# A change to a kernel

A Trainium2 kernel in Tile for eight cores. Each change is traced through the code before it is run; then its result is given, and at the end why.

## The reference

~~~python
import math
import jax, jax.numpy as jnp
from jax import lax
import numpy as np
D_MODEL = 2048
BATCH = 1
SEQ = 512
DEPTH = 1
SGU_WIDTH = D_MODEL // 2
SGU_CHUNK = 128
SGU_GROUPS = 8
SGU_GROUP_DIM = SGU_WIDTH // SGU_GROUPS
HY_WIDTH = D_MODEL // 2
HY_ORDER = 2
HY_SHORT = 3
HY_EMB = 33
HY_BANDS = (HY_EMB - 1) // 2
HY_FILTER_HIDDEN = 64
HY_DIRS = 2
HY_DECAY_TARGET = 1e-2
HY_FAST_DECAY = 0.3
HY_SLOW_DECAY = 1.5
HY_FILTER_INIT_SCALE = 0.05
N_BRANCHES = 2
D_FF = 4 * D_MODEL
IN_WIDTH = 2 * SGU_WIDTH + (HY_ORDER + 1) * HY_WIDTH + N_BRANCHES * D_MODEL
N_MOD = 6
DEEPNORM_ALPHA = (2.0 * DEPTH) ** 0.25
DEEPNORM_BETA = (8.0 * DEPTH) ** -0.25
LN_EPS = 1e-5
kernel_name = "hybrid_gmlp_hyena_deepnorm_adaln_block"
def layer_norm(x, g, b):
    xf = x.astype(jnp.float32)
    mu = jnp.mean(xf, axis=-1, keepdims=True)
    var = jnp.mean(jnp.square(xf - mu), axis=-1, keepdims=True)
    y = (xf - mu) * lax.rsqrt(var + LN_EPS) * g.astype(jnp.float32) + b.astype(jnp.float32)
    return y.astype(x.dtype)
def spatial_gating(u, v, ln_g, ln_b, w_s, b_s):
    bsz, s, _ = v.shape
    n_chunks = s // SGU_CHUNK
    vn = layer_norm(v, ln_g, ln_b).reshape(bsz, n_chunks, SGU_CHUNK, SGU_GROUPS, SGU_GROUP_DIM)
    mixed = jnp.einsum('gqp,bnpgc->bnqgc', w_s, vn) + b_s.T[None, None, :, :, None]
    return u * mixed.reshape(bsz, s, SGU_WIDTH)
def short_conv(z, w, b):
    s = z.shape[1]
    pad = HY_SHORT // 2
    zp = jnp.pad(z, ((0, 0), (pad, HY_SHORT - 1 - pad), (0, 0)))
    return sum(w[j] * zp[:, j:j + s] for j in range(HY_SHORT)) + b
def hyena_filters(L, w1, b1, w2, b2, freq, w3):
    f32 = jnp.float32
    t = jnp.linspace(0.0, 1.0, L, dtype=f32)[:, None]
    omega = 2.0 * math.pi * jnp.arange(L, dtype=f32)[:, None] / L
    bands = jnp.linspace(1e-4, HY_BANDS - 1, HY_BANDS, dtype=f32)[None, :]
    feats = jnp.concatenate([t, jnp.cos(bands * omega), -jnp.sin(bands * omega)], axis=-1)
    fr = freq.astype(f32)
    h = jnp.sin(fr * (feats @ w1.astype(f32) + b1.astype(f32)))
    h = jnp.sin(fr * (h @ w2.astype(f32) + b2.astype(f32)))
    h = h @ w3.astype(f32)
    min_decay = math.log(HY_DECAY_TARGET) / HY_SLOW_DECAY
    max_decay = math.log(HY_DECAY_TARGET) / HY_FAST_DECAY
    deltas = jnp.abs(jnp.linspace(min_decay, max_decay, HY_WIDTH, dtype=f32))
    window = jnp.exp(-t * deltas)
    return h.reshape(L, HY_DIRS, HY_ORDER, HY_WIDTH) * window[:, None, None, :]
def two_sided_spectrum(h_fwd, h_bwd):
    L, ch = h_fwd.shape
    k = jnp.concatenate([h_fwd.at[0].add(h_bwd[0]), jnp.zeros((1, ch), h_fwd.dtype), h_bwd[:0:-1]], axis=0)
    return jnp.fft.rfft(k, axis=0)
def fft_long_conv(u, k_spec, skip):
    L = u.shape[1]
    uf = u.astype(jnp.float32)
    y = jnp.fft.irfft(jnp.fft.rfft(uf, n=2 * L, axis=1) * k_spec[None], n=2 * L, axis=1)[:, :L]
    return (y + uf * skip.astype(jnp.float32)).astype(u.dtype)
def hyena(z, conv_w, conv_b, w1, b1, w2, b2, freq, w3, skip):
    z = short_conv(z, conv_w, conv_b)
    v, x1, x2 = jnp.split(z, HY_ORDER + 1, axis=-1)
    filt = hyena_filters(z.shape[1], w1, b1, w2, b2, freq, w3)
    y = v
    for n, gate in enumerate((x1, x2)):
        k_spec = two_sided_spectrum(filt[:, 0, n], filt[:, 1, n])
        y = gate * fft_long_conv(y, k_spec, skip[n])
    return y
def setup_float32(seed: int = 0) -> dict:
    key = jax.random.key(0)
    keys = iter(jax.random.split(key, 40))
    D = D_MODEL
    L = DEPTH
    def nrm(shape, scale):
        return jax.random.normal(next(keys), shape, jnp.float32) * scale
    return {
        "x": nrm((BATCH, SEQ, D), 1.0),
        "c": nrm((BATCH, D), 1.0),
        "w_ada": nrm((L, D, N_MOD * D), 0.5 * D ** -0.5),
        "b_ada": nrm((L, N_MOD * D), 0.02),
        "w_in": nrm((L, D, IN_WIDTH), D ** -0.5),
        "b_in": nrm((L, IN_WIDTH), 0.02),
        "sgu_ln_g": 1.0 + nrm((L, SGU_WIDTH), 0.05),
        "sgu_ln_b": nrm((L, SGU_WIDTH), 0.02),
        "sgu_w": nrm((L, SGU_GROUPS, SGU_CHUNK, SGU_CHUNK), SGU_CHUNK ** -0.5),
        "sgu_b": 1.0 + nrm((L, SGU_GROUPS, SGU_CHUNK), 0.1),
        "hy_conv_w": nrm((L, HY_SHORT, (HY_ORDER + 1) * HY_WIDTH), HY_SHORT ** -0.5),
        "hy_conv_b": nrm((L, (HY_ORDER + 1) * HY_WIDTH), 0.02),
        "hy_w1": nrm((L, HY_EMB, HY_FILTER_HIDDEN), HY_EMB ** -0.5),
        "hy_b1": nrm((L, HY_FILTER_HIDDEN), 0.1),
        "hy_w2": nrm((L, HY_FILTER_HIDDEN, HY_FILTER_HIDDEN), HY_FILTER_HIDDEN ** -0.5),
        "hy_b2": nrm((L, HY_FILTER_HIDDEN), 0.1),
        "hy_freq": 1.0 + nrm((L, HY_FILTER_HIDDEN), 0.1),
        "hy_w3": nrm((L, HY_FILTER_HIDDEN, HY_DIRS * HY_ORDER * HY_WIDTH), HY_FILTER_INIT_SCALE * HY_FILTER_HIDDEN ** -0.5),
        "hy_skip": nrm((L, HY_ORDER, HY_WIDTH), 0.5),
        "w_branch_a": nrm((L, SGU_WIDTH, D), DEEPNORM_BETA * SGU_WIDTH ** -0.5),
        "w_branch_b": nrm((L, HY_WIDTH, D), DEEPNORM_BETA * HY_WIDTH ** -0.5),
        "w_o": nrm((L, D, D), DEEPNORM_BETA * D ** -0.5),
        "b_o": nrm((L, D), 0.02),
        "ln1_g": 1.0 + nrm((L, D), 0.05),
        "ln1_b": nrm((L, D), 0.02),
        "w_m1": nrm((L, D, D_FF), DEEPNORM_BETA * D ** -0.5),
        "b_m1": nrm((L, D_FF), 0.02),
        "w_m2": nrm((L, D_FF, D), DEEPNORM_BETA * D_FF ** -0.5),
        "b_m2": nrm((L, D), 0.02),
        "ln2_g": 1.0 + nrm((L, D), 0.05),
        "ln2_b": nrm((L, D), 0.02),
    }
def reference_float32(x, c, w_ada, b_ada, w_in, b_in, sgu_ln_g, sgu_ln_b, sgu_w, sgu_b,
              hy_conv_w, hy_conv_b, hy_w1, hy_b1, hy_w2, hy_b2, hy_freq, hy_w3, hy_skip,
              w_branch_a, w_branch_b, w_o, b_o, ln1_g, ln1_b,
              w_m1, b_m1, w_m2, b_m2, ln2_g, ln2_b):
    split_pts = [SGU_WIDTH, 2 * SGU_WIDTH, 2 * SGU_WIDTH + (HY_ORDER + 1) * HY_WIDTH]
    cond = jax.nn.silu(c)
    for l in range(DEPTH):
        mod = (cond @ w_ada[l] + b_ada[l])[:, None, :]
        sh1, sc1, g1, sh2, sc2, g2 = jnp.split(mod, N_MOD, axis=-1)
        h = x * (1.0 + sc1) + sh1
        z = h @ w_in[l] + b_in[l]
        z_u, z_v, z_h, z_g = jnp.split(z, split_pts, axis=-1)
        y_a = spatial_gating(jax.nn.gelu(z_u, approximate=False), jax.nn.gelu(z_v, approximate=False),
                             sgu_ln_g[l], sgu_ln_b[l], sgu_w[l], sgu_b[l]) @ w_branch_a[l]
        y_b = hyena(z_h, hy_conv_w[l], hy_conv_b[l], hy_w1[l], hy_b1[l], hy_w2[l], hy_b2[l],
                    hy_freq[l], hy_w3[l], hy_skip[l]) @ w_branch_b[l]
        gate_a, gate_b = jnp.split(jax.nn.sigmoid(z_g), N_BRANCHES, axis=-1)
        mix = (gate_a * y_a + gate_b * y_b) @ w_o[l] + b_o[l]
        x = layer_norm(DEEPNORM_ALPHA * x + g1 * mix, ln1_g[l], ln1_b[l])
        h = x * (1.0 + sc2) + sh2
        f = jnp.square(jax.nn.relu(h @ w_m1[l] + b_m1[l])) @ w_m2[l] + b_m2[l]
        x = layer_norm(DEEPNORM_ALPHA * x + g2 * f, ln2_g[l], ln2_b[l])
    return x
_drawn_inputs = setup_float32
def setup_float32(seed=0):
    import zlib
    import numpy as np
    out = dict(_drawn_inputs(seed))
    spreads = {}
    factors = {'b_ada': 7.731,
     'b_in': 8.0,
     'sgu_ln_g': 64.0,
     'sgu_ln_b': 200.0,
     'sgu_b': 64.0,
     'hy_conv_w': 2.674,
     'hy_conv_b': 8.0,
     'hy_w1': 4.505,
     'hy_b1': 8.0,
     'hy_w2': 3.888,
     'hy_b2': 8.0,
     'hy_freq': 8.0,
     'hy_w3': 3.717,
     'hy_skip': 2.926,
     'b_o': 45.618,
     'ln1_b': 2.839,
     'b_m1': 8.0,
     'b_m2': 8.0,
     'ln2_b': 2.772}
    for name, (base, spread) in spreads.items():
        noise = np.random.default_rng([zlib.crc32(name.encode()), seed]).standard_normal(out[name].shape)
        drawn = base * np.exp(spread * noise) if base else spread * noise
        out[name] = __import__('jax').numpy.asarray(drawn.astype(out[name].dtype))
    for name, factor in factors.items():
        out[name] = (out[name] * factor).astype(out[name].dtype)
    return out
def setup_inputs():
    return {k: jnp.asarray(v).astype(jnp.bfloat16) for k, v in setup_float32(0).items()}
def reference(**inputs):
    out = reference_float32(**{k: v.astype(jnp.float32) for k, v in inputs.items()})
    return jax.tree.map(lambda v: v.astype(jnp.bfloat16), out)
~~~

## The kernel

This version passes the check below. Parts that the changes do not touch are left out, as marked.

~~~python
import math
from contextlib import contextmanager
import ml_dtypes
import numpy as np
import concourse.bass as bass
import concourse.tile as tile
from concourse import mybir
BF = mybir.dt.bfloat16
F32 = mybir.dt.float32
ACT = mybir.ActivationFunctionType
ALU = mybir.AluOpType
AX = mybir.AxisListType
GROUPS = [list(range(8))]
AXES = ("core_a", "core_b", "hbm")
L = 512
ALPHA = 2.0 ** 0.25
EPS = 1e-5
MAGIC = 1.5 * 2.0 ** 23
def input_shard_spec():
    return {
        "x": (None, AXES, None),
        "c": (None, AXES),
# ... lines 23 to 39 left out
def _split3(a):
    a = a.astype(np.float32)
    hi = a.astype(ml_dtypes.bfloat16)
    r = a - hi.astype(np.float32)
    mid = r.astype(ml_dtypes.bfloat16)
    lo = (r - mid.astype(np.float32)).astype(ml_dtypes.bfloat16)
    return hi, mid, lo
def _tiles(m):
    return np.ascontiguousarray(m.reshape(-1, 128, m.shape[1]).transpose(1, 0, 2))
# ... lines 49 to 75 left out
def kernel(tc, ins, outs):
    nc = tc.nc
    class Ordered:
        def __init__(self, eng, names):
            self.eng, self.names = eng, names
        def __getattr__(self, n):
            f = getattr(self.eng, n)
            if n not in self.names:
                return f
            return lambda *a, **k: tc.keep_in_program_order(f(*a, **k))
# ... lines 86 to 90 left out
    K = {n: nc.inline_tensor(a, name="const_" + n) for n, a in _constants().items()}
    I = {n: a for n, a in ins.items()}
    out = outs[0]
    dma = Ordered(nc.sync, ("dma_start",)).dma_start
    with tc.sbuf_pool(name="sb", bufs=1) as sb, tc.psum_pool(name="ps", bufs=1) as pp:
        def T(shape, dt=F32, name=None, tag=None):
            return sb.tile(list(shape), dt, name=name, tag=tag or name)
        def acc(name):
            return pp.tile([128, 512], F32, name=name, tag="acc", bufs=3)
        def ch(name):
            return pp.tile([128, 512], F32, name=name, tag="ch", bufs=3)
        turn = [0]
        def any_acc(name):
            turn[0] += 1
            return (acc, ch)[turn[0] % 2](name)
        def sm(name, shape=(128, 512), dt=F32):
            return pp.tile(list(shape), dt, name=name, tag="sm", bufs=2)
        def pinned(ins):
            seen = nc.cur_bb.bb.instructions
            at = next(i for i in range(len(seen) - 1, -1, -1) if seen[i] is ins)
            prev = next((i for i in reversed(seen[:at]) if i.engine == ins.engine), None)
            if prev is not None:
                tc.add_manual_dep(ins, prev.name, mybir.DependencyInfo(mybir.DependencyClass.NoSync, mybir.DependencyReason.DATA),
                                  reason="program order")
        @contextmanager
        def block(outs_, n, name):
            with tc.collective(replica_groups=GROUPS, shared_outs=outs_, sems=n, stream=name) as cc:
                for sig in cc.barrier_signals:
                    pinned(sig)
                yield cc
        def send(cc, i, dst, src, sync, pat, form="repeat"):
            inc = cc.remote_dma_broadcast_einops(dst, src, remote_sem=cc.sems[i], **{form: pat})
            pinned(cc.last_trigger.ins)
            cc.wait_inc(cc.sems[i], inc, acquire=[sync])
        def xchg(dst, src, pat, name):
            with block([dst], 1, name) as cc:
                send(cc, 0, dst, src, cc.shared_outs[0], pat)
# ... lines 128 to 132 left out
        def load_wada1(i):
            dma(out=wada1[:, :, i * 1024:(i + 1) * 1024], in_=wav[:, :, i * 1024:(i + 1) * 1024])
# ... lines 135 to 138 left out
        dma(out=xt[:, 0:1024], in_=I["x"][0][:, 0:1024])
# ... lines 140 to 161 left out
        KS = [2 * r + j for j in range(2) for r in range(8)]
        def load_win(k):
            dma(out=win[:, k], in_=w5[k * 128:(k + 1) * 128, :, bass.ds(pid * 128, 128)])
        load_win(0)
        dma(out=xt[:, 1024:2048], in_=I["x"][0][:, 1024:2048])
        w3 = T([64, 4, 128], BF, "w3", tag="a1")
        wind = T([128, 4, 128], BF, "wind", tag="a2")
        skr = T([1, 2, 128], BF, "skr")
        ct = T([128, 16384], BF, "ct")
        xall = rt[:, 8192:16384].rearrange("p (j r f) -> p j r f", r=8, j=2)
        xk = rt[:, 8192:16384].rearrange("p (j r k t) -> p j k r t", r=8, j=2, k=8)
        def xf(k):
            return ct[:, k * 512:(k + 1) * 512]
        wo = ct[:, 8192:12288].rearrange("p (k c) -> p k c", c=256)
        gt = ct[:, 12288:14336].rearrange("p (n a c) -> p n a c", n=4, c=128)
        spec = ct[:, 14336:16384].rearrange("p (k i o c) -> p k i o c", k=4, i=2, o=2)
        et = T([128, 16384], BF, "et")
        kdft = et[:, 0:2048].rearrange("p (i a n f) -> p i a n f", i=2, a=2, n=2)
        fdft = et[:, 4096:6144].rearrange("p (i n f) -> p i n f", i=2, n=2)
        idft = et[:, 6144:8192].rearrange("p (i n f) -> p i n f", i=2, n=4)
        yall = [et[:, 0:4096].rearrange("p (r f) -> p r f", r=8), et[:, 8192:12288].rearrange("p (r f) -> p r f", r=8)]
        wba = et[:, 12288:14336].rearrange("p (k c) -> p k c", c=256)
        wbb = et[:, 14336:16384].rearrange("p (k c) -> p k c", c=256)
        xto = T([128, 2, 512], BF, "xto")
        pxt = [sm(f"pxt{j}", (128, 512), BF) for j in range(2)]
        def transpose_x(j):
            for k in range(8):
                pe.transpose(pxt[j][:, k * 64:(k + 1) * 64], xt[:, (8 * j + k) * 128:(8 * j + k + 1) * 128], eye[0:64, 0:64])
        ones = T([128, 128], BF, "ones")
        v.memset(ones[:], 1.0)
        onesf = T([1, 128], F32, "onesf")
        v.memset(onesf[:], 1.0)
        pc = pp.tile([128, 2], BF, name="pc", tag="ch", bufs=3)
        pe.transpose(pc[:, 0:2], crow[:], eye[0:2, 0:2])
        csil = T([128, 2], BF, "csil")
        s.activation(csil[:], pc[:, 0:2], ACT.Silu)
        transpose_x(0)
        v.tensor_copy(xto[:, 0, :], pxt[0][:])
        mods = T([128, 96], F32, "mods")
        fb = T([64, 3], F32, "fb")
        h1 = T([64, 512], F32, "h1", tag="q4")
        w2 = T([64, 64], F32, "w2")
        def sin_layer(p_in, b, nm):
            y = T([64, 512], F32, "sy" + nm, tag=f"q{b}")
            v.tensor_scalar(y[:], p_in, fb[:, 2:3], fb[:, b:b + 1], ALU.mult, ALU.add)
            n = T([64, 512], F32, "sn" + nm, tag="q2")
            v.tensor_scalar(n[:], y[:], MAGIC, MAGIC, ALU.add, ALU.subtract)
            v.tensor_tensor(y[:], y[:], n[:], ALU.subtract)
            return y
        def first_layer():
            pr0 = pp.tile([128, 4], BF, name="pr0", tag="ch", bufs=3)
            pe.transpose(pr0[0:64, 0:3], rowsf[:], eye[0:3, 0:3])
            col0 = T([64, 3], F32, "col0")
            v.tensor_copy(col0[:], pr0[0:64, 0:3])
            v.tensor_scalar(fb[:, 2:3], col0[:, 2:3], 1.0 / (2 * math.pi), None, ALU.mult)
            v.tensor_scalar(fb[:, 0:2], col0[:, 0:2], fb[:, 2:3], None, ALU.mult)
            p1 = acc("p1")
            for i in range(3):
                pe.matmul(p1[0:64, :], w1[:], feats[:, i, :], start=(i == 0), stop=(i == 2))
            y1 = sin_layer(p1[0:64, :], 0, "1")
            y1s.append(y1)
            v.tensor_copy(w2[:], w2r[:])
        p2 = acc("p2")
        y1s = []
        def second_layer():
            s.activation(h1[:], y1s[0][:], ACT.Sin, scale=6.283185)
            pe.matmul(p2[0:64, :], w2[:], h1[:], start=True, stop=True)
        def modpart(lo, hi, wsl, nm, p=None):
            n = hi - lo
            pm = p or any_acc("pm" + nm)
            for q in range(n):
                for j in range(2):
                    pe.matmul(pm[:, q:q + 1], wsl(j, q), csil[:, j:j + 1], start=(j == 0), stop=(j == 1))
            part = T([128, n], F32, "mpart" + nm)
            s.copy(part[:], pm[:, 0:n])
            return part
        def modsum(al, lo, hi):
            v.tensor_reduce(mods[:, lo:hi], al.rearrange("p r f -> p f r"), AX.X, ALU.add)
            v.tensor_tensor(mods[:, lo:hi], mods[:, lo:hi], badc[:, lo:hi], ALU.add)
        pb = sm("pb", (128, 96), BF)
        badc = T([128, 96], F32, "badc")
        def bias():
            pe.transpose(pb[:], badar[:], eye[0:96, 0:96])
            v.tensor_copy(badc[:], pb[:])
        def mpiece(h, nm, p=None):
            return modpart(0, 16, lambda j, q: wada1[:, j, (q // 8 * 16 + 8 * h + q % 8) * 128:(q // 8 * 16 + 8 * h + q % 8 + 1) * 128], nm, p=p)
        mv = mods[:, 0:32].rearrange("p (s h k) -> p h s k", s=2, h=2)
        bav = badc[:, 0:32].rearrange("p (s h k) -> p h s k", s=2, h=2)
        sc1p = T([128, 16], F32, "sc1p")
        def modsum1(h, al):
            v.tensor_reduce(mv[:, h], al[:].rearrange("p r (s k) -> p s k r", s=2), AX.X, ALU.add)
            v.tensor_tensor(mv[:, h], mv[:, h], bav[:, h], ALU.add)
            v.tensor_scalar(sc1p[:, 8 * h:8 * h + 8], mods[:, 16 + 8 * h:24 + 8 * h], 1.0, None, ALU.add)
        def modulate(k):
            v.tensor_scalar(xf(k).rearrange("p (r t) -> p r t", r=8), xk[:, k // 8, k % 8], sc1p[:, k:k + 1], mods[:, k:k + 1], ALU.mult, ALU.add)
        mpa = mpiece(0, "a")
        v.tensor_copy(win[0:1, 1, 0, 0:1], mpa[0:1, 0:1])
        bias()
        first_layer()
        transpose_x(1)
        s.copy(xto[:, 1, :], pxt[1][:])
        small = []
        small.append(lambda: dma(out=rowsa[0:5, :], in_=bv[0:5120].rearrange("(g c) -> g c", c=1024)[:, bass.ds(pid * 128, 128)]))
        for t in range(3):
            small.append(lambda t=t: dma(out=rowsa[9 + 3 * t:12 + 3 * t, :],
                         in_=I["hy_conv_w"][0, t, :].rearrange("(g c) -> g c", c=1024)[:, bass.ds(pid * 128, 128)]))
        small.append(lambda: dma(out=rowsa[18:21, :], in_=I["hy_conv_b"][0, :].rearrange("(g c) -> g c", c=1024)[:, bass.ds(pid * 128, 128)]))
        vbr = T([1, 128], BF, "vbr")
        small.append(lambda: dma(out=vbr[:], in_=bv[1024:2048][bass.ds(pid * 128, 128)].unsqueeze(0)))
        sgw = T([128, 128], BF, "sgw")
        small.append(lambda: dma(out=sgw[:], in_=I["sgu_w"][0, 0]))
        lbrb = T([1, 128], BF, "lbrb")
        small.append(lambda: dma(out=lbrb[:], in_=I["sgu_ln_b"][:, :]))
        sbrb = T([1, 128], BF, "sbrb")
        small.append(lambda: dma(out=sbrb[:], in_=I["sgu_b"][0]))
        for g in range(2):
            small.append(lambda g=g: dma(out=rowsa[5 + 2 * g:7 + 2 * g, :],
                         in_=bv[5120 + 2048 * g:7168 + 2048 * g][bass.ds(pid * 256, 256)].rearrange("(a b) -> a b", b=128)))
        small.append(lambda: dma(out=rowsb[0:1, :], in_=I["sgu_ln_g"][:, :]))
        small.append(lambda: dma(out=rowsb[1:3, :], in_=I["b_o"][0, :].rearrange("(a b) -> a b", b=128)))
        for j, n in ((24, "ln1_g"), (26, "ln1_b")):
            small.append(lambda j=j, n=n: dma(out=rowsb[j - 21:j - 19, :], in_=I[n][0, bass.ds(pid * 256, 256)].rearrange("(a b) -> a b", b=128)))
        small.append(lambda: dma(out=rowsb[7:15, :], in_=I["b_m1"][0, :].rearrange("(a b) -> a b", b=128)))
        for k in range(1, 16):
            load_win(k)
# ... lines 287 to 289 left out
            elif k == 9:
                dma(out=w3[:], in_=I["hy_w3"][0].rearrange("h (g c) -> h g c", c=1024)[:, :, bass.ds(pid * 128, 128)])
                dma(out=wind[:], in_=K["win"][bass.ds(pid, 1), :, :, :].rearrange("o p n c -> (o p) n c"))
                dma(out=skr[:], in_=I["hy_skip"][:, :, :])
            elif k == 11:
# ... lines 295 to 297 left out
        for g in range(2):
            for q in range(2):
                dma(out=wgt[:, g, 8 * q:8 * q + 8, :], in_=w4[:, g, 8 * q:8 * q + 8, bass.ds(pid * 256, 256)])
                if small:
                    small.pop(0)()
# ... lines 303 to 308 left out
        dma(out=lrow[0:16, :], in_=I["ln1_g"][0, :].rearrange("(a b) -> a b", b=128))
        dma(out=lrow[16:32, :], in_=I["ln1_b"][0, :].rearrange("(a b) -> a b", b=128))
        dma(out=wba, in_=I["w_branch_a"][0].rearrange("(k p) c -> p k c", p=128))
        dma(out=wbb, in_=I["w_branch_b"][0].rearrange("(k p) c -> p k c", p=128))
        wada2 = rt[:].rearrange("p (b j c) -> p b j c", b=4, j=2)
        wm1 = rt[:].rearrange("p (b k c) -> p b k c", b=4, k=16)
        l2r = T([128, 3, 256], BF, "l2r")
        def load_ada(a, z):
            for i in range(a, z):
                dma(out=wada2[:, i], in_=wav[:, :, 4096 + i * 2048:6144 + i * 2048])
        load_ada(0, 2)
        def load_late():
            load_ada(3, 4)
            dma(out=wo, in_=I["w_o"][0].rearrange("(k p) c -> p k c", p=128))
            for j, n in enumerate(("ln2_g", "ln2_b", "b_m2")):
                dma(out=l2r[:, j, :], in_=I[n][:, :].to_broadcast([128, 256]))
        w3p = T([64, 2, 2, 128], BF, "w3p", tag="a3")
        def w3_sums():
            v.tensor_tensor(w3p[:, 0], w3[:, 0:2], w3[:, 2:4], ALU.add)
            v.tensor_tensor(w3p[:, 1], w3[:, 0:2], w3[:, 2:4], ALU.subtract)
        def filt(n):
            p = (acc if n == 2 else sm)(f"pg{n}")
            pe.matmul(p[:], h2f[:, n * 128:(n + 1) * 128], w3p[:].rearrange("h a b c -> h (a b c)"), start=True, stop=True)
            v.tensor_tensor(gt[:, n], p[:].rearrange("p (a c) -> p a c", c=128),
                            wind[:, n, :].unsqueeze(1).to_broadcast([128, 4, 128]), ALU.mult)
            if n == 0:
                v.scalar_tensor_tensor(gt[0:1, 0, 0:2, :], skr[:], 1.0 / 512.0, gt[0:1, 0, 0:2, :], ALU.mult, ALU.add)
        pacc = {g: (ch if g > 1 else acc)(f"pin{g}") for g in range(5)}
        def inproj(k):
            for g in (2, 3, 4, 0):
                pe.matmul(pacc[g][:], win[:, k, g, :], xf(k), start=(k == 0), stop=(k == 15))
            for n in range(4):
                pe.matmul(pacc[1][:, n * 128:(n + 1) * 128], xf(k)[:, n * 128:(n + 1) * 128], win[:, k, 1, :],
                          start=(k == 0 and n == 0), stop=False, skip_group_check=True)
        def spectrum(kt):
            ps = [sm(f"psp{kt}{a}") for a in range(2)]
            for a in range(2):
                for ri in range(2):
                    for n in range(2):
                        pe.matmul(ps[a][:, ri * 256:(ri + 1) * 256], kdft[:, ri, a, n, kt * 128:(kt + 1) * 128],
                                  gt[:, 2 * a + n, 2 * ri:2 * ri + 2, :].rearrange("p a c -> p (a c)"), start=(n == 0), stop=(n == 1))
            se = T([128, 512], F32, f"se{kt}", tag="q3")
            s.copy(se[:], ps[0][:])
            for a, op in ((0, ALU.add), (1, ALU.subtract)):
                v.tensor_tensor(spec[:, kt + 2 * a].rearrange("p a b c -> p (a b c)"), se[:], ps[1][:], op)
        mal = [T([128, 8, 16], F32, f"mal1{h}") for h in range(2)]
        xown = T([128, 8, 2, 64], BF, "xown", tag="st1")
        with block([mal[0][:], mal[1][:], xall, xown[:]], 5, "in") as cc:
            send(cc, 0, mal[0][:], mpa[:], mal[0][:], "R p f -> S p R f")
            send(cc, 1, xall[:, 0], xto[:, 0, :], xall[:, 0], "R p f -> S p R f")
            modsum1(0, mal[0])
            for k in range(8):
                modulate(k)
            inproj(0)
            second_layer()
            y2 = sin_layer(p2[0:64, :], 1, "2")
            for k in range(1, 4):
                inproj(k)
            mpb1 = mpiece(1, "b1", sm("pmb1"))
            h2f = T([64, 512], BF, "h2f", tag="a4")
            s.activation(h2f[:], y2[:], ACT.Sin, scale=6.283185)
            send(cc, 2, mal[1][:], mpb1[:], mal[1][:], "R p f -> S p R f")
            send(cc, 3, xall[:, 1], xto[:, 1, :], xall[:, 1], "R p f -> S p R f")
            send(cc, 4, xown[:].rearrange("p r j t -> p r (j t)"),
                 xto[:].rearrange("p h (s q) -> p (h s) q", s=4), xown[:].rearrange("p r j t -> p r (j t)"),
                 "R p S f -> S p R f", "rearrange")
            for k in range(4, 8):
                inproj(k)
            modsum1(1, mal[1])
            for k in range(8, 16):
                modulate(k)
        for i in range(8, 16):
            inproj(i)
            if i == 10:
                w3_sums()
# ... lines 384 to 392 left out
            if i == 11:
                wsT = T([128, 128], BF, "wsT")
                pwt = sm("pwt", (128, 128), BF)
                pe.transpose(pwt[:], sgw[:], eye[:])
                v.tensor_copy(wsT[:], pwt[:])
            if i == 12:
                prs = sm("prs")
                pe.matmul(prs[0:1, 0:128], ones[:, 0:1], wsT[:], start=True, stop=True)
                rsr = T([1, 128], F32, "rsr", tag="vsq")
                v.tensor_copy(rsr[:], prs[0:1, 0:128])
# ... lines 403 to 423 left out
        def conv_a(g):
            s.activation(zps[g][:, 1:513], pacc[2 + g][:], ACT.Identity, bias=cola[:, 2 + g:3 + g])
            s.activation(c0s[g][:], zps[g][:, 0:512], ACT.Identity, bias=cola[:, 18 + g:19 + g], scale=cola[:, 9 + g:10 + g])
        def conv_v(g):
            zp, c0 = zps[g], c0s[g]
            v.scalar_tensor_tensor(c0[:], zp[:, 1:513], cola[:, 12 + g:13 + g], c0[:], ALU.mult, ALU.add)
            v.scalar_tensor_tensor(zc[:, g, :], zp[:, 2:514], cola[:, 15 + g:16 + g], c0[:], ALU.mult, ALU.add)
        ut = T([128, 4, 128], BF, "ut0", tag="b0")
        x1t = T([128, 4, 128], BF, "x1t", tag="b1")
        def fold(src):
            eo = T([128, 2, 256], BF, f"eo{src}", tag=("b2", "b3")[src])
            v.tensor_tensor(eo[:, 0, :], zc[:, src, 0:256], zc[:, src, 511:255:-1], ALU.add)
            v.tensor_tensor(eo[:, 1, :], zc[:, src, 0:256], zc[:, src, 511:255:-1], ALU.subtract)
            return eo
        def tok_major(src, dst, eo):
            p = sm(f"pzt{src}", (128, 512), BF)
            for n in range(4):
                pe.transpose(p[:, n * 128:(n + 1) * 128], eo[:, n // 2, n % 2 * 128:n % 2 * 128 + 128], eye[:])
            v.tensor_copy(dst[:].rearrange("p n c -> p (n c)"), p[:])
        gates = [[T([128, 512], BF, f"gate{g}{j}") for j in range(2)] for g in range(2)]
        pgt = []
        def gate_steps():
            for g in range(2):
                for j in range(2):
                    p = acc(f"pgt{g}{j}")
                    for k in range(16):
                        pe.matmul(p[:], wgt[:, g, k, j * 128:(j + 1) * 128], xf(k), start=(k == 0), stop=(k == 15))
                        if k == 15:
                            s.activation(gates[g][j][:], p[:], ACT.Sigmoid, bias=cola[:, 5 + 2 * g + j:6 + 2 * g + j])
                        yield
        steps = gate_steps()
        def fill(n):
            for _ in range(n):
                next(steps, None)
# ... lines 458 to 467 left out
        uT = T([128, 512], BF, "uT", tag="a0")
        vg = T([128, 4, 128], F32, "vg", tag="q5")
        vst = T([128, 8], F32, "vst")
        vsq = T([128, 128], F32, "vsq")
        for n in range(4):
            s.activation(vg[:, n, :], pacc[1][:, n * 128:(n + 1) * 128], ACT.Gelu, accum_out=vst[:, n:n + 1])
        s.activation(uT[:], pacc[0][:], ACT.Gelu, bias=cola[:, 0:1])
        for n in range(4):
            s.activation(vsq[:], vg[:, n, :], ACT.Square, accum_out=vst[:, 4 + n:5 + n])
        s.copy(wada2[0:1, 2, 0, 0:1], vst[0:1, 0:1])
        load_ada(2, 3)
        vsa = T([128, 8, 8], F32, "vsa")
        with block([vsa[:], yall[0], yall[1]], 3, "y") as cc:
            send(cc, 0, vsa[:], vst[:], vsa[:], "R p f -> S p R f")
            yfs = [T([128, 4, 128], BF, f"yf{i}", tag=("b3", "a1")[i]) for i in range(2)]
            def forward(o, u):
                pf = [ch(f"pf{o}{i}") for i in range(2)]
                for i in range(2):
                    for kt in range(4):
                        for n in range(2):
                            pe.matmul(pf[i][:, kt * 128:(kt + 1) * 128], fdft[:, i, n, kt * 128:(kt + 1) * 128], u[:, 2 * i + n, :],
                                      start=(n == 0), stop=(n == 1))
                return pf
            def product(o, pf):
                uc = pf[0][:].rearrange("p (k c) -> p k c", c=128)
                us = pf[1][:].rearrange("p (k c) -> p k c", c=128)
                kr = spec[:, :, 0, o, :]
                ki = spec[:, :, 1, o, :]
                tmp = [T([128, 4, 128], BF, f"ct{i}", tag=f"q{i}") for i in range(4)]
                v.tensor_tensor(tmp[0][:], uc, kr, ALU.mult)
                v.tensor_tensor(tmp[3][:], uc, ki, ALU.mult)
                v.tensor_tensor(tmp[1][:], us, ki, ALU.mult)
                v.tensor_tensor(yfs[0][:], tmp[0][:], tmp[1][:], ALU.subtract)
                v.tensor_tensor(tmp[2][:], us, kr, ALU.mult)
                v.tensor_tensor(yfs[1][:], tmp[2][:], tmp[3][:], ALU.add)
# ... lines 503 to 545 left out
            fill(9)
            pmx = sm("pmx")
            for n in range(4):
                pe.matmul(pmx[:, n * 128:(n + 1) * 128], vn[:, n, :], wsT[:], start=True, stop=True)
            mx = T([128, 4, 128], F32, "mx", tag="q4")
            v.scalar_tensor_tensor(mx[:], pmx[:].rearrange("p (n q) -> p n q", q=128), colb[:, 0:1],
                                   rb[:].unsqueeze(1).to_broadcast([128, 4, 128]), ALU.mult, ALU.add)
            ya = T([128, 512], BF, "ya", tag="a3")
            v.tensor_tensor(ya[:], mx[:].rearrange("p n q -> p (n q)"), uT[:], ALU.mult)
            send(cc, 1, yall[0], ya[:], yall[0], "R p f -> S p R f")
            fill(5)
            pi = ch("pi1")
            for i in range(2):
                for kt in range(4):
                    pe.matmul(pi[:, i * 256:(i + 1) * 256], yfs[i][:, kt, :], idft[:, i, kt, :], start=(kt == 0), stop=(kt == 3))
            yb = T([128, 512], BF, "yb", tag="b4")
            di = T([128, 256], F32, "di", tag="q2")
            s.copy(di[:], pi[:, 256:512])
            sd = T([128, 2, 256], F32, "sd", tag="q3")
            v.tensor_tensor(sd[:, 0, :], pi[:, 0:256], di[:], ALU.add)
            v.tensor_tensor(sd[:, 1, :], pi[:, 0:256], di[:], ALU.subtract)
            v.tensor_tensor(yb[:, 0:256], sd[:, 0, :], zc[:, 2, 0:256], ALU.mult)
            v.tensor_tensor(yb[:, 511:255:-1], sd[:, 1, :], zc[:, 2, 511:255:-1], ALU.mult)
            send(cc, 2, yall[1], yb[:], yall[1], "R p f -> S p R f")
            v.tensor_copy(wada2[0:1, 3, 0, 0:1], yb[0:1, 0:1])
            load_late()
        fill(64)
        mpb = modpart(32, 80, lambda j, q: wada2[:, q // 16, j, q % 16 * 128:(q % 16 + 1) * 128], "b")
        malb = T([128, 8, 48], F32, "malb", tag="mal")
        mixall = ct[:, 0:8192].rearrange("p (h r j f) -> p h r j f", h=2, r=8, j=2)
        qall = T([128, 2, 8, 2, 258], BF, "qall", tag="RD")
        stall = T([8, 2, 2, 512], BF, "stall", tag="SZ")
        malg = T([128, 8, 16], F32, "malg")
        ta = T([128, 2, 512], F32, "ta", tag="RJ")
        m1v = I["w_m1"][0].rearrange("(k p) c -> p k c", p=128)
        m2v = I["w_m2"][0].rearrange("(r f p) c -> p f r c", r=8, f=8)
        wm2 = et[:].rearrange("p (f r c) -> p f r c", f=8, r=8)
        def load_wm1(c):
            for q in range(2):
                dma(out=wm1[:, c, 8 * q:8 * q + 8, :], in_=m1v[:, 8 * q:8 * q + 8, c * 256:(c + 1) * 256])
        def bra(h):
            hs = slice(h * 256, (h + 1) * 256)
            for j in range(2):
                p = acc(f"pa{h}{j}")
                for k in range(8):
                    pe.matmul(p[:, 0:256], wba[:, k, j * 128:(j + 1) * 128], yall[0][:, k, hs], start=(k == 0), stop=(k == 7))
                v.tensor_tensor(ta[:, j, hs], p[:, 0:256], gates[0][j][:, hs], ALU.mult)
        lng = T([128, 32], F32, "lng")
        pidv = nc.vector.partition_id()
        own = T([128, 4, 2], F32, "own")
        gall = T([128, 16], F32, "gall")
        ball = T([128, 16], F32, "ball")
        gown = T([128, 2], F32, "gown")
        gbo = T([128, 2], F32, "gbo")
        with block([mixall, qall[:], stall[:], malg[:], malb[:]], 12, "mid") as cc:
            send(cc, 11, malb[:], mpb[:], malb[:], "R p f -> S p R f")
            plr = sm("plr", (128, 32), BF)
            pe.transpose(plr[:], lrow[:], eye[0:32, 0:32])
            v.tensor_copy(lng[:], plr[:])
            bra(0)
            for h in range(2):
                hs = slice(h * 256, (h + 1) * 256)
                for j in range(2):
                    mix = T([128, 256], BF, f"mix{h}{j}", tag=f"b{2 * h + j}")
                    p = ch(f"pbh{h}{j}")
                    for k in range(8):
                        pe.matmul(p[:, 0:256], wbb[:, k, j * 128:(j + 1) * 128], yall[1][:, k, hs], start=(k == 0), stop=(k == 7))
                    tb = T([128, 256], F32, f"tb{j}", tag=("a2", "a4")[j])
                    v.tensor_tensor(tb[:], p[:, 0:256], gates[1][j][:, hs], ALU.mult)
                    v.tensor_tensor(mix[:], tb[:], ta[:, j, hs], ALU.add)
                    send(cc, 2 * h + j, mixall[:, h, :, j, :], mix[:], mixall[:, h, :, j, :], "R p f -> S p R f")
                v.tensor_copy(wm1[0:1, h, 0:16:8, 0:1], mix[0:1, 0:2].unsqueeze(2))
                load_wm1(h)
                if h == 0:
                    bra(1)
            mpg = modpart(80, 96, lambda j, q: wada2[:, 3, j, q * 128:(q + 1) * 128], "g")
            send(cc, 10, malg[:], mpg[:], malg[:], "R p f -> S p R f")
            modsum(malb[:], 32, 80)
            for i in range(3):
                v.tensor_copy(own[:, i, :], mods[:, bass.ds(pidv * 2 + (32 + 16 * i), 2)])
            v.tensor_tensor(gbo[:], own[:, 0, :], colb[:, 1:3], ALU.mult)
            xb = [T([128, 512], F32, f"xb{j}", tag=f"q{2 + j}") for j in range(2)]
            for j in range(2):
                v.tensor_scalar(xb[j][:].rearrange("p (r t) -> p r t", t=64), xown[:, :, j, :], ALPHA, gbo[:, j:j + 1], ALU.mult, ALU.add)
            v.scalar_tensor_tensor(gown[:], own[:, 2, :], 1.0, colb[:, 3:5], ALU.add, ALU.mult)
            v.scalar_tensor_tensor(gall[:], mods[:, 64:80], 1.0, lng[:, 0:16], ALU.add, ALU.mult)
            v.scalar_tensor_tensor(ball[:], mods[:, 64:80], 1.0, lng[:, 16:32], ALU.add, ALU.mult)
            v.tensor_tensor(ball[:], ball[:], mods[:, 48:64], ALU.add)
            qf = qall[:, 0].rearrange("p r j f -> p (r j) f")
            v.tensor_copy(qf[:, :, 256], gall[:])
# ... lines 636 to 639 left out
            def project(h, j):
                hs = slice(h * 256, (h + 1) * 256)
                q = T([128, 256], BF, f"qs{h}{j}", tag=("b4", "a3", "b2", "b3")[2 * h + j])
                p = any_acc(f"po{h}{j}")
                for i, k in enumerate(KS):
                    pe.matmul(p[:, 0:256], wo[:, k, j * 128:(j + 1) * 128], mixall[:, h, k // 2, k % 2, :], start=(i == 0), stop=(i == 15))
                v.scalar_tensor_tensor(r1[:, j, hs], p[:, 0:256], own[:, 0, j:j + 1], xb[j][:, hs], ALU.mult, ALU.add)
                s.activation(q[:], r1[:, j, hs], ACT.Copy, scale=gown[:, j:j + 1])
                v.tensor_copy(rbf[:, j, hs], r1[:, j, hs])
                s.activation(rsq[:, j, hs], r1[:, j, hs], ACT.Square)
                send(cc, 4 + 2 * h + j, qall[:, h, :, j, 0:256], q[:], qall[:, h, :, j, :], "R p f -> S p R f")
                if h == 1:
                    c = 2 + j
                    v.tensor_copy(wm1[0:1, c, 0:16:8, 0:1], q[0:1, 0:2].unsqueeze(2))
                    load_wm1(c)
            def sums(h):
                hs = slice(h * 256, (h + 1) * 256)
                pst = sm(f"pst{h}")
                for i, t in ((0, rbf), (1, rsq)):
                    for j in range(2):
                        pe.matmul(pst[0:1, i * 256:(i + 1) * 256], ones[:, 0:1], t[:, j, hs], start=(j == 0), stop=(j == 1))
                st = T([1, 2, 512], BF, f"st{h}")
                v.tensor_copy(st[:, 0, :], pst[0:1, :])
                v.tensor_tensor(st[:, 1, :], pst[0:1, :], st[:, 0, :], ALU.subtract)
                send(cc, 8 + h, stall[:, h], st[:], stall[:, h], "R p a f -> S (R p) a f")
            project(0, 0)
            project(0, 1)
            project(1, 0)
            sums(0)
            project(1, 1)
            def up(h, f):
                n = 258 if h == 0 else 256
                p = any_acc(f"pm1{h}{f}")
                for i, k in enumerate(KS):
                    pe.matmul(p[:, 0:n], wm1[:, f // 2, k, f % 2 * 128:f % 2 * 128 + 128], qall[:, h, k // 2, k % 2, 0:n],
                              start=(i == 0), stop=(i == 15))
                return p
            pm = {(0, 0): up(0, 0)}
            sums(1)
        modsum(malg[:], 80, 96)
        v.tensor_copy(own[:, 3, :], mods[:, bass.ds(pidv * 2 + 80, 2)])
        mub = T([128, 512], F32, "mub", tag="z0")
        rstd = T([128, 512], F32, "rstd", tag="z1")
        std = T([128, 512], F32, "std", tag="z2")
        var = T([128, 512], F32, "var", tag="q0")
        gb = T([128, 8, 2], F32, "gb")
        rst2 = T([128, 4], F32, "rst2")
        fall0 = T([128, 8, 8, 256], BF, "fall0", tag="RB")
        fall = [fall0[:], ct[:].rearrange("p (f r c) -> p f r c", f=8, r=8)]
        ftb = T([128, 4, 256], BF, "ftb", tag="q1")
        def stats(h):
            hs = slice(h * 256, (h + 1) * 256)
            ps = sm(f"pstb{h}")
            for i in range(2):
                pe.matmul(ps[:], ones[0:8, :], stall[:, h, i, :], start=(i == 0), stop=(i == 1))
            v.tensor_scalar(mub[:, hs], ps[:, 0:256], 1.0 / 2048.0, None, ALU.mult)
            v.tensor_tensor(var[:, hs], mub[:, hs], mub[:, hs], ALU.mult)
            v.scalar_tensor_tensor(var[:, hs], ps[:, 256:512], 1.0 / 2048.0, var[:, hs], ALU.mult, ALU.subtract)
            v.tensor_scalar(var[:, hs], var[:, hs], EPS, None, ALU.add)
            s.activation(std[:, hs], var[:, hs], ACT.Sqrt)
        def tok_scale(h):
            hs = slice(h * 256, (h + 1) * 256)
            pr2 = sm(f"pr2{h}")
            for n in range(2):
                pe.matmul(pr2[:, n:n + 1], rstd[0:1, h * 256 + n * 128:h * 256 + (n + 1) * 128], onesf[0:1, 0:1], start=True, stop=True)
            v.tensor_copy(rst2[:, 2 * h:2 * h + 2], pr2[:, 0:2])
            v.tensor_tensor(rst2[:, 2 * h:2 * h + 2], rst2[:, 2 * h:2 * h + 2], rst2[:, 2 * h:2 * h + 2], ALU.mult)
# ... lines 707 to 712 left out
        def g2_diag():
            v.tensor_scalar(lg[:, 0, :], colb[:, 3:5], ALPHA, None, ALU.mult)
            v.tensor_scalar(lg[:, 1, :], colb[:, 5:7], ALPHA, None, ALU.mult)
            for j in range(2):
                v.tensor_scalar(dg[:, j, :], eye[:], own[:, 3, j:j + 1], None, ALU.mult)
            v.tensor_copy(dgh[:, 0], dg[:])
            v.tensor_tensor(dgh[:, 1], dg[:], dgh[:, 0], ALU.subtract)
        def g2_rows():
            pg2 = sm("pg2")
            for i in range(2):
                pe.matmul(pg2[:, 0:256], ones[:], dgh[:, i].rearrange("p j c -> p (j c)"), start=(i == 0), stop=(i == 1))
            v.tensor_copy(g2b[:], pg2[:, 0:256])
            v.tensor_tensor(gbm2[:], g2b[:], l2r[:, 2, :], ALU.mult)
        def residual(h, j):
            hs = slice(h * 256, (h + 1) * 256)
            v.tensor_tensor(r1[:, j, hs], r1[:, j, hs], mub[:, hs], ALU.subtract)
            v.tensor_tensor(r1[:, j, hs], r1[:, j, hs], rstd[:, hs], ALU.mult)
            v.tensor_scalar(x1[:, j, hs], r1[:, j, hs], lg[:, 0, j:j + 1], lg[:, 1, j:j + 1], ALU.mult, ALU.add)
        sall = [T([128, 8, 2], F32, f"sall{n}") for n in range(4)]
        with block(fall + [sall[0][:]], 17, "ffn") as cc:
            for h in range(2):
                hs = slice(h * 256, (h + 1) * 256)
                for f in range(8):
# ... lines 736 to 744 left out
                    v.scalar_tensor_tensor(a[:], mub[:, hs], gb[:, f, 0:1], p[:, 0:256], ALU.mult, ALU.add)
                    v.scalar_tensor_tensor(a[:], std[:, hs], gb[:, f, 1:2], a[:], ALU.mult, ALU.add)
                    ft = T([128, 256], BF, f"ft{f}", tag=("b4", "a3", "b0", "b1")[f])[:] if f < 4 else ftb[:, f - 4, :]
                    if h == 0:
                        v.tensor_copy(wm2[0:1, f, 0, 0:1], a[0:1, 0:1])
                        dma(out=wm2[:, f], in_=m2v[:, f])
                    s.activation(a[:], a[:], ACT.Relu)
                    s.activation(ft, a[:], ACT.Square)
                    send(cc, 8 * h + f, fall[h][:, f], ft, fall[h][:, f], "R p f -> S p R f")
                    if f == 3:
                        v.reciprocal(rstd[:, hs], std[:, hs])
                    if f == 4 and h == 0:
                        g2_diag()
                    if f == 7:
                        tok_scale(h)
                        if h == 0:
                            g2_rows()
                    if f in (5, 6):
                        residual(h, f - 5)
            base = T([128, 4, 256], F32, "base", tag="RJ")
            oall = T([128, 4, 8, 256], BF, "oall", tag="RD")
            def down(n):
                p = any_acc(f"pm2{n}")
                fo = fall[n // 2][:, :, :, (n % 2) * 128:(n % 2) * 128 + 128]
                for f in range(8):
                    for r in range(8):
                        pe.matmul(p[:, 0:256], fo[:, f, r, :], wm2[:, f, r, :], start=(f == 0 and r == 0), stop=(f == 7 and r == 7))
                    if n == 0 and f < 4:
                        px = sm(f"px1{f}", (128, 256), BF)
                        for j in range(2):
                            pe.transpose(px[:, j * 128:(j + 1) * 128], x1[:, j, f * 128:(f + 1) * 128], eye[:])
# ... lines 776 to 781 left out
                v.tensor_reduce(s2[:, 0:1], r2[:], AX.X, ALU.add)
                s.activation(r2s[:], r2[:], ACT.Square, scale=2048.0 ** -0.5, accum_out=s2[:, 1:2])
                return r2, s2
            def norm(n, r2):
                m2 = T([128, 4], F32, f"m2_{n % 2}")
                v.tensor_reduce(m2[:, 0:2], sall[n][:].rearrange("p r f -> p f r"), AX.X, ALU.add)
                v.scalar_tensor_tensor(m2[:, 2:3], m2[:, 0:1], 1.0 / 2048.0 ** 2, m2[:, 0:1], ALU.mult, ALU.mult)
                v.scalar_tensor_tensor(m2[:, 2:3], m2[:, 1:2], EPS, m2[:, 2:3], ALU.add, ALU.subtract)
                s.activation(m2[:, 2:3], m2[:, 2:3], ACT.Sqrt)
                v.tensor_scalar(m2[:, 0:1], m2[:, 0:1], 1.0 / 2048.0, None, ALU.mult)
                v.scalar_tensor_tensor(r2[:], r2[:], m2[:, 0:1], l2r[:, 0, :], ALU.subtract, ALU.mult)
                v.reciprocal(m2[:, 3:4], m2[:, 2:3])
                yo = T([128, 256], BF, f"yo{n % 2}", tag=f"b{2 + n % 2}")
                v.scalar_tensor_tensor(yo[:], r2[:], m2[:, 3:4], l2r[:, 1, :], ALU.mult, ALU.add)
                return yo
# ... lines 797 to 812 left out
~~~

## The check

Each version is built for the chip and then run in the instruction-level simulator with its race detector on. The run must end, and the outputs must be finite and agree with the reference within bounds. A version can fail by a data race, a semaphore race, a deadlock, NaN or inf, wrong values, a read of memory that it has not written, or a refusal by the build. The simulator fills memory that was never written with NaN and refuses most reads of bytes that still belong to an earlier tile. Tile gives a tile its slot at its first write; tiles of one tag take their slots in the order in which the code first writes them, while other ready work may be reordered; a deadlock over slots is found when the kernel is built. The race detector takes semaphore waits and drains, with what follows from them, as order. Queue order serves between TensorE's matmuls and transposes, except in the row-tile case below; on another engine it does not order a compute instruction's write after an earlier compute instruction's read, whatever the distance. It also counts as data races, when nothing orders them, two engines on one PSUM bank and 32-partition quadrant, reads included; two matmuls from different row tiles of one tiling mode into one bank and quadrant; and two Pool instructions in which different Q7 cores both read or both write the same 16 partitions, the cores being counted from each operand's start partition. A wait on an engine's compute instruction covers its earlier compute instructions. Most reads of SBUF or PSUM bytes last written under another tensor's name are refused, padding included.

## Change 1, to the kernel above

~~~diff
--- before.py
+++ after.py
@@ -184,9 +184,15 @@
         wbb = et[:, 14336:16384].rearrange("p (k c) -> p k c", c=256)
         xto = T([128, 2, 512], BF, "xto")
         pxt = [sm(f"pxt{j}", (128, 512), BF) for j in range(2)]
+        def warm(n):
+            p = acc("warm")
+            for _ in range(n):
+                pe.matmul(p[:], ones[:], wsrc, start=True, stop=True)
         def transpose_x(j):
             for k in range(8):
                 pe.transpose(pxt[j][:, k * 64:(k + 1) * 64], xt[:, (8 * j + k) * 128:(8 * j + k + 1) * 128], eye[0:64, 0:64])
+        wsrc = ct[:, 0:512]
+        v.memset(wsrc, 1.0)
         ones = T([128, 128], BF, "ones")
         v.memset(ones[:], 1.0)
         onesf = T([1, 128], F32, "onesf")
@@ -224,7 +230,6 @@
         p2 = acc("p2")
         y1s = []
         def second_layer():
-            s.activation(h1[:], y1s[0][:], ACT.Sin, scale=6.283185)
             pe.matmul(p2[0:64, :], w2[:], h1[:], start=True, stop=True)
         def modpart(lo, hi, wsl, nm, p=None):
             n = hi - lo
@@ -259,7 +264,9 @@
         bias()
         first_layer()
         transpose_x(1)
+        warm(6)
         s.copy(xto[:, 1, :], pxt[1][:])
+        s.activation(h1[:], y1s[0][:], ACT.Sin, scale=6.283185)
         small = []
         small.append(lambda: dma(out=rowsa[0:5, :], in_=bv[0:5120].rearrange("(g c) -> g c", c=1024)[:, bass.ds(pid * 128, 128)]))
         for t in range(3):
@@ -317,11 +324,6 @@
             for i in range(a, z):
                 dma(out=wada2[:, i], in_=wav[:, :, 4096 + i * 2048:6144 + i * 2048])
         load_ada(0, 2)
-        def load_late():
-            load_ada(3, 4)
-            dma(out=wo, in_=I["w_o"][0].rearrange("(k p) c -> p k c", p=128))
-            for j, n in enumerate(("ln2_g", "ln2_b", "b_m2")):
-                dma(out=l2r[:, j, :], in_=I[n][:, :].to_broadcast([128, 256]))
         w3p = T([64, 2, 2, 128], BF, "w3p", tag="a3")
         def w3_sums():
             v.tensor_tensor(w3p[:, 0], w3[:, 0:2], w3[:, 2:4], ALU.add)
@@ -353,25 +355,21 @@
                 v.tensor_tensor(spec[:, kt + 2 * a].rearrange("p a b c -> p (a b c)"), se[:], ps[1][:], op)
         mal = [T([128, 8, 16], F32, f"mal1{h}") for h in range(2)]
         xown = T([128, 8, 2, 64], BF, "xown", tag="st1")
-        with block([mal[0][:], mal[1][:], xall, xown[:]], 5, "in") as cc:
+        with block([mal[0][:], mal[1][:], xall], 4, "in") as cc:
             send(cc, 0, mal[0][:], mpa[:], mal[0][:], "R p f -> S p R f")
             send(cc, 1, xall[:, 0], xto[:, 0, :], xall[:, 0], "R p f -> S p R f")
             modsum1(0, mal[0])
             for k in range(8):
                 modulate(k)
-            inproj(0)
+            for k in range(4):
+                inproj(k)
+            mpb1 = mpiece(1, "b1", sm("pmb1"))
             second_layer()
             y2 = sin_layer(p2[0:64, :], 1, "2")
-            for k in range(1, 4):
-                inproj(k)
-            mpb1 = mpiece(1, "b1", sm("pmb1"))
             h2f = T([64, 512], BF, "h2f", tag="a4")
             s.activation(h2f[:], y2[:], ACT.Sin, scale=6.283185)
             send(cc, 2, mal[1][:], mpb1[:], mal[1][:], "R p f -> S p R f")
             send(cc, 3, xall[:, 1], xto[:, 1, :], xall[:, 1], "R p f -> S p R f")
-            send(cc, 4, xown[:].rearrange("p r j t -> p r (j t)"),
-                 xto[:].rearrange("p h (s q) -> p (h s) q", s=4), xown[:].rearrange("p r j t -> p r (j t)"),
-                 "R p S f -> S p R f", "rearrange")
             for k in range(4, 8):
                 inproj(k)
             modsum1(1, mal[1])
@@ -474,11 +472,15 @@
         s.activation(uT[:], pacc[0][:], ACT.Gelu, bias=cola[:, 0:1])
         for n in range(4):
             s.activation(vsq[:], vg[:, n, :], ACT.Square, accum_out=vst[:, 4 + n:5 + n])
-        s.copy(wada2[0:1, 2, 0, 0:1], vst[0:1, 0:1])
-        load_ada(2, 3)
+        s.copy(wada2[0:1, 2:4, 0, 0:1], vst[0:1, 0:2].unsqueeze(2))
+        load_ada(2, 4)
+        dma(out=wo, in_=I["w_o"][0].rearrange("(k p) c -> p k c", p=128))
         vsa = T([128, 8, 8], F32, "vsa")
-        with block([vsa[:], yall[0], yall[1]], 3, "y") as cc:
+        with block([vsa[:], xown[:], yall[0], yall[1]], 4, "y") as cc:
             send(cc, 0, vsa[:], vst[:], vsa[:], "R p f -> S p R f")
+            send(cc, 3, xown[:].rearrange("p r j t -> p r (j t)"),
+                 xto[:].rearrange("p h (s q) -> p (h s) q", s=4), xown[:].rearrange("p r j t -> p r (j t)"),
+                 "R p S f -> S p R f", "rearrange")
             yfs = [T([128, 4, 128], BF, f"yf{i}", tag=("b3", "a1")[i]) for i in range(2)]
             def forward(o, u):
                 pf = [ch(f"pf{o}{i}") for i in range(2)]
@@ -567,8 +569,6 @@
             v.tensor_tensor(yb[:, 0:256], sd[:, 0, :], zc[:, 2, 0:256], ALU.mult)
             v.tensor_tensor(yb[:, 511:255:-1], sd[:, 1, :], zc[:, 2, 511:255:-1], ALU.mult)
             send(cc, 2, yall[1], yb[:], yall[1], "R p f -> S p R f")
-            v.tensor_copy(wada2[0:1, 3, 0, 0:1], yb[0:1, 0:1])
-            load_late()
         fill(64)
         mpb = modpart(32, 80, lambda j, q: wada2[:, q // 16, j, q % 16 * 128:(q % 16 + 1) * 128], "b")
         malb = T([128, 8, 48], F32, "malb", tag="mal")
@@ -618,8 +618,6 @@
                 load_wm1(h)
                 if h == 0:
                     bra(1)
-            mpg = modpart(80, 96, lambda j, q: wada2[:, 3, j, q * 128:(q + 1) * 128], "g")
-            send(cc, 10, malg[:], mpg[:], malg[:], "R p f -> S p R f")
             modsum(malb[:], 32, 80)
             for i in range(3):
                 v.tensor_copy(own[:, i, :], mods[:, bass.ds(pidv * 2 + (32 + 16 * i), 2)])
@@ -650,8 +648,10 @@
                 send(cc, 4 + 2 * h + j, qall[:, h, :, j, 0:256], q[:], qall[:, h, :, j, :], "R p f -> S p R f")
                 if h == 1:
                     c = 2 + j
-                    v.tensor_copy(wm1[0:1, c, 0:16:8, 0:1], q[0:1, 0:2].unsqueeze(2))
-                    load_wm1(c)
+                    if j == 0:
+                        v.tensor_copy(wm1[0:1, c, 0:16:8, 0:1], q[0:1, 0:2].unsqueeze(2))
+                    if j == 0:
+                        load_wm1(c)
             def sums(h):
                 hs = slice(h * 256, (h + 1) * 256)
                 pst = sm(f"pst{h}")
@@ -667,6 +667,11 @@
             project(1, 0)
             sums(0)
             project(1, 1)
+            mpg = modpart(80, 96, lambda j, q: wada2[:, 3, j, q * 128:(q + 1) * 128], "g")
+            load_wm1(3)
+            for j, n in enumerate(("ln2_g", "ln2_b", "b_m2")):
+                dma(out=l2r[:, j, :], in_=I[n][:, :].to_broadcast([128, 256]))
+            send(cc, 10, malg[:], mpg[:], malg[:], "R p f -> S p R f")
             def up(h, f):
                 n = 258 if h == 0 else 256
                 p = any_acc(f"pm1{h}{f}")
@@ -676,8 +681,6 @@
                 return p
             pm = {(0, 0): up(0, 0)}
             sums(1)
-        modsum(malg[:], 80, 96)
-        v.tensor_copy(own[:, 3, :], mods[:, bass.ds(pidv * 2 + 80, 2)])
         mub = T([128, 512], F32, "mub", tag="z0")
         rstd = T([128, 512], F32, "rstd", tag="z1")
         std = T([128, 512], F32, "std", tag="z2")
@@ -751,6 +754,9 @@
                     s.activation(a[:], a[:], ACT.Relu)
                     s.activation(ft, a[:], ACT.Square)
                     send(cc, 8 * h + f, fall[h][:, f], ft, fall[h][:, f], "R p f -> S p R f")
+                    if f == 3 and h == 0:
+                        modsum(malg[:], 80, 96)
+                        v.tensor_copy(own[:, 3, :], mods[:, bass.ds(pidv * 2 + 80, 2)])
                     if f == 3:
                         v.reciprocal(rstd[:, hs], std[:, hs])
                     if f == 4 and h == 0:
~~~

### Trace

**Step 1. Hunks in order.**
- `warm(n)`: a PSUM tile of tag `acc`, written by n matmuls of `ones` and `wsrc`. `wsrc = ct[:, 0:512]` gets a memset of 1.0; those bytes are also `xf(0)`.
- The `h1` Sin (tag `q4`) moves from `second_layer` to just after the `xto` half 1 copy. `warm(6)` follows `transpose_x(1)`.
- `load_late` goes away.
- Block `in`: `xown` leaves, 5 sems become 4. `inproj(0..3)` and `mpb1` now precede `second_layer`.
- The `wada2` gate and load cover pieces 2 and 3; the `wo` DMA follows.
- Block `y`: `xown` enters, 3 sems become 4, with send 3.
- `mpg` and send 10 move after `project(1, 1)`, with `load_wm1(3)` and the `l2r` loads. The gate for c = 3 goes.
- `modsum(malg)` and the `own[:, 3]` copy move into block `ffn`, at f = 3, h = 0.

**Step 2. Does `warm` read written bytes, and can its bytes be overwritten too early?**
`v.memset(wsrc, 1.0)` and `v.memset(ones[:], 1.0)` stand before the call. `wsrc` is 128 x 512 bf16, and `ones` is 128 x 128, so the output is 128 x 512 fp32, one 2 KiB bank, the limit the Trainium skill gives for one matmul in its PSUM page. The next writer of `ct[:, 0:512]` is `modulate(0)` on VectorE. It overlaps in the same tensor, so it receives a wait on the last warm matmul. The output is never read. Six matmuls with `start=True` overwrite one another on TensorE, for which queue order serves. This closes.

**Step 3. Do the `acc` slots still work, with three buffers?**
`mpa` has turn 1, so it takes `ch`. First writes of `acc` in code order are now `p1`, `warm`, `pin0`, `pin1`, `p2`. By hand: `p1` takes slot A, `warm` B, `pin0` C. `pin1` needs A, which frees once `sin_layer` 1 has read `p1` through `v.tensor_scalar(y[:], p_in, ...)`; that waits on no later matmul. `p2` needs B, free after the sixth warm matmul. Then `pg2` takes B after `sin_layer` 2 reads `p2`. `pin0` and `pin1` stay until the Gelus, as before, leaving one slot for `pgt`. The `p2 = acc("p2")` call comes early, but a slot is given at the first write. No cycle.

**Step 4. The `sm` order.**
First writes are `pxt0`, `pb`, `pxt1`, `pmb1`. `pb` is read by the `badc` copy, and `pxt1` by `s.copy(xto[:, 1, :], pxt[1][:])`. The move of `mpb1` before `second_layer` adds no `sm` tile between. The part is copied out by `s.copy(part[:], ...)`. Closed.

**Step 5. Is `y1s[0]` there when `h1` is computed?**
`first_layer()` executes `y1s.append(y1)` two calls earlier. `h1` depends on `y1` alone, with no remote data, so ScalarE cannot be held by a peer there. Between the old and new positions the printed code writes no other `q4` tile; `mx` comes much later. Lines 140 to 161 are left out and may hold another user of the tag. `second_layer` still multiplies `w2` (copied in `first_layer`) by `h1`, and the Sin's input and scale are unchanged.

**Step 6. Semaphore indices.**
Block `in` has 4 sems and sends 0, 1, 2, 3. Block `y` has 4 and sends 0, 3, 1, 2. Each index is used once. Block `mid` keeps 12, with 11, 0 to 3, 4, 5, 6, 8, 7, 10, 9: every index from 0 to 11 once. Every core runs the same order, and each send precedes its own wait. Moving send 10 therefore cannot make one core wait for a send that a peer places behind it.

**Step 7. `xown` arrives later: who reads it, and is its source alive?**
The source `xto` is written by the two early copies and by nothing printed afterwards. The destination is listed in the new `shared_outs`, so peers write only after this block's barrier signal. Its reader is `xb[j]` in block `mid`, after `cc.wait_inc(..., acquire=[sync])` in `y`. The tag is `st1`, and `sums(1)` makes a tile named `st1`: 1 x 2 x 512 bf16 is 2048 bytes per partition, and `xown` is 8 x 2 x 64 bf16, also 2048. `st1` is first written after `project(1, 1)`, whose code follows the `xb` lines, so it waits for `xown`'s release, and those reads depend on nothing in `sums(1)`. No deadlock there.

**Step 8. The early load of `wada2[:, 3]`: does it overwrite live bytes of `xall`?**
`wada2[:, 3]` is `rt` elements 12288 to 16383. `xall` starts at 8192 with j stride 8 x 512 = 4096, so j = 1 is exactly that range. Its readers are `modulate(8)` to `modulate(15)` in block `in`, before the load in code. They follow the acquire of send 3, so all eight peers' parts have landed before they read. Both the DMA and `s.copy(wada2[0:1, 2:4, 0, 0:1], ...)` wait for those reads. The copy's shapes are (1, 2, 1) on both sides, and `vst` columns 0 and 1 come from the Gelu accumulations for n = 0 and 1. The load then overwrites the two gate elements. Closed by `load_ada(2, 4)` being ordered behind the copy through the overlap.

**Step 9. The early `wo`.**
`wo` is `ct` 8192 to 12287. `xf(15)` ends at 8192, `gt` begins at 12288, and `mixall` is 0 to 8191. Nothing live is there, and `project` reads it after the DMA.

**Step 10. `mpg` and `load_wm1(3)` share `rt` 12288 to 16383. Which goes first?**
`mpg = modpart(80, 96, ...)` reads `wada2[:, 3]`; `load_wm1(3)` stands on the next line and waits for these matmuls. Before it, `load_wm1(0)`, `(1)` and `(2)` touch `rt` 0 to 12287 only. For h = 1, j = 0, c = 2 is loaded; for j = 1 nothing is, so c = 3 cannot be loaded early. `up(0, 0)` uses c = 0, and f = 6, 7 use c = 3, which is loaded. Losing the c = 3 gate loses no dependence, since the gate's source `q` is not what protected the bytes.

**Step 11. Does `any_acc` shift into a blockage?**
`b` is turn 2 (`acc`). The four `po` tiles take turns 3 to 6 (`ch`, `acc`, `ch`, `acc`), `mpg` turn 7 (`ch`), `up(0, 0)` turn 8 (`acc`), as it was. Each earlier one is read by VectorE or ScalarE right after its matmuls. Only `up(0, 0)` stays live into `ffn`.

**Step 12. Late reads: `malg`, `own[:, 3]`, `l2r`.**
Send 10 acquires `malg` in `mid`; `modsum(malg[:], 80, 96)` runs at f = 3, h = 0, then the `own[:, 3, :]` copy. The first printed reader, `g2_diag()`, is at f = 4, h = 0, after both in code. `badc[:, 80:96]` was written by `bias()`. `l2r` is filled in `mid`; `gbm2` in `g2_rows` reads it at f = 7, then `norm`. Lines 707 to 712 and 736 to 744 are left out; no printed line reads `own[:, 3]` earlier.

**Step 13. Weighing.**
No step leaves a fault. The riskiest new access is the ScalarE write and DMA into `wada2[:, 3]` over `xall[:, 1]`, closed by the preceding `modulate(k)` loop over 8 to 15, whose reads both must wait for. Next is `load_wm1(3)` over `wada2[:, 3]`, closed by its place after `mpg`. The forecast is that the version will pass; the remaining doubt lies in tags in the unseen lines.

Verdict before the run: it passes the check (chance of passing: 88 in 100).

### Result

The version passed the check.

## Why change 1 passed

A near version gave wrong values:

~~~text
AssertionError: relative error 1.554843e-01 > 2e-2
assert 0.15548426533013512 < 0.02
~~~

From that version to this one:

~~~diff
--- before.py
+++ after.py
@@ -231,5 +231,4 @@
         y1s = []
         def second_layer():
-            s.activation(h1[:], y1s[0][:], ACT.Sin, scale=6.283185)
             pe.matmul(p2[0:64, :], w2[:], h1[:], start=True, stop=True)
         def modpart(lo, hi, wsl, nm, p=None):
@@ -268,4 +267,5 @@
         warm(6)
         s.copy(xto[:, 1, :], pxt[1][:])
+        s.activation(h1[:], y1s[0][:], ACT.Sin, scale=6.283185)
         small = []
         small.append(lambda: dma(out=rowsa[0:5, :], in_=bv[0:5120].rearrange("(g c) -> g c", c=1024)[:, bass.ds(pid * 128, 128)]))
@@ -649,6 +649,8 @@
                 if h == 1:
                     c = 2 + j
-                    v.tensor_copy(wm1[0:1, c, 0:16:8, 0:1], q[0:1, 0:2].unsqueeze(2))
-                    load_wm1(c)
+                    if j == 0:
+                        v.tensor_copy(wm1[0:1, c, 0:16:8, 0:1], q[0:1, 0:2].unsqueeze(2))
+                    if j == 0:
+                        load_wm1(c)
             def sums(h):
                 hs = slice(h * 256, (h + 1) * 256)
@@ -666,7 +668,8 @@
             sums(0)
             project(1, 1)
+            mpg = modpart(80, 96, lambda j, q: wada2[:, 3, j, q * 128:(q + 1) * 128], "g")
+            load_wm1(3)
             for j, n in enumerate(("ln2_g", "ln2_b", "b_m2")):
                 dma(out=l2r[:, j, :], in_=I[n][:, :].to_broadcast([128, 256]))
-            mpg = modpart(80, 96, lambda j, q: wada2[:, 3, j, q * 128:(q + 1) * 128], "g")
             send(cc, 10, malg[:], mpg[:], malg[:], "R p f -> S p R f")
             def up(h, f):
~~~

The easiest place to break is `rt`, elements 12288 to 16383, which `wada2[:, 3]` and `wm1[:, 3]` share. `mpg` needs the ada weights there, and `up` at f = 6 and 7 needs the `w_m1` columns. Within one tensor, Tile derives dependences from the order in which the code names the accesses, so the load must stand after the last read of the old contents.

In this version only j = 0 loads inside `project` (c = 2). `load_wm1(3)` stands on the line after `mpg = modpart(80, 96, ...)`, so its DMA waits for those matmuls.

The near version ran `load_wm1(c)` for h = 1, j = 1 inside `project(1, 1)`, with `mpg` after it. `mpg` then read `w_m1` values as ada weights. The bytes were written and ordered under the same tensor, so neither a race nor a stale read was raised. This made the modulation part 80 to 96 wrong, hence `own[:, 3]` (g2) and, through `g2_diag` and `g2_rows`, `g2b` and `gbm2`, giving "relative error 1.554843e-01 > 2e-2". The message names no line. The moved `h1` Sin computes the same values, so it does not explain the error; neither difference was run alone.

The kernel before the change placed `mpg` before the first `project`. The rule comes from the code and Tile's dependence tracking.

On a chip. No chip run of this version is shown, and a pass in the simulator leaves that open.

The trace in hindsight. Step 10 decided it: `load_wm1(3)` "waits for these matmuls", and j = 1 loads nothing inside `project`. The recount agrees: four pieces of 4096 elements, so c = 3 is 12288 to 16383; f = 6, 7 give `f // 2` = 3; the turns give `mpg` 7 and `up(0, 0)` 8; `xown` and `st1` are 2048 bytes each. One count is false: step 5 puts `first_layer()` two calls before the Sin, but `transpose_x(1)`, `warm(6)` and `s.copy(xto[:, 1, :], pxt[1][:])` stand between, so it is four calls earlier; the order, and so the conclusion, holds. Step 13 ranked the `xall` overlap first, while the near version broke at its second place. The pass settles the doubt about unseen users of the tags in steps 5 and 13, and about unseen readers of `own[:, 3]` in step 12, for the build and simulator alone; steps 5 and 12 rested partly on left-out lines.

To carry over. When a matmul that reads a reused weight buffer is moved later, check in code order that every reload of the same range of that tensor stands after it; within one tensor, a reload placed earlier is correctly synchronised and silently supplies the wrong data.
